# A change to a kernel

A Trainium2 kernel in raw Bass. Each change is traced through the code before it is run; then its result is given, and at the end why.

## The inputs

From the reference program:

~~~python
D_MODEL = 1024
BATCH = 1
SEQ = 1024
DEPTH = 1
N_BRANCHES = 4
BRANCH_WIDTH = D_MODEL // 4
RMS_EPS = 1e-6
CONV_WIDTH = 4
GLA_HEADS = 4
GLA_DV = BRANCH_WIDTH // GLA_HEADS
GLA_DK = GLA_DV // 2
GLA_RANK = 16
GLA_GATE_NORM = 16.0
GLA_CHUNK = 64
GLA_QK_W = GLA_HEADS * GLA_DK
GLA_V_W = GLA_HEADS * GLA_DV
LRU_WIDTH = BRANCH_WIDTH
LRU_BLOCKS = 4
LRU_C = 8.0
DIFF_HEADS = 4
DIFF_DV = BRANCH_WIDTH // DIFF_HEADS
DIFF_DH = DIFF_DV // 2
DIFF_QK_W = DIFF_HEADS * 2 * DIFF_DH
DIFF_V_W = DIFF_HEADS * DIFF_DV
Q_BLOCK = 128
GDN_HEADS = 4
GDN_DK = BRANCH_WIDTH // GDN_HEADS
GDN_DV = BRANCH_WIDTH // GDN_HEADS
GDN_CHUNK = 64
GDN_QK_W = GDN_HEADS * GDN_DK
GDN_V_W = GDN_HEADS * GDN_DV
IN_SPLITS = (GLA_QK_W, GLA_QK_W, GLA_V_W, GLA_V_W, 2 * GLA_RANK,
             LRU_WIDTH, LRU_WIDTH,
             DIFF_QK_W, DIFF_QK_W, DIFF_V_W,
             2 * GDN_QK_W + GDN_V_W, GDN_V_W, 4 * GDN_HEADS)
D_IN = sum(IN_SPLITS)
MEM_LEN = 256
XATTN_HEADS = 4
TOP_K = 2
~~~

The reference program's inputs, by name, type and shape:

~~~text
x: float32 [1, 1024, 1024]
mem: float32 [1, 256, 1024]
mix_norm: float32 [1, 1024]
w_in: float32 [1, 1024, 3120]
gla_lr_up: float32 [1, 2, 16, 128]
gla_lr_bias: float32 [1, 2, 128]
gla_norm: float32 [1, 64]
lru_conv_w: float32 [1, 4, 256]
lru_conv_b: float32 [1, 256]
lru_w_a: float32 [1, 2, 4, 64, 64]
lru_b_a: float32 [1, 2, 256]
lru_w_x: float32 [1, 2, 4, 64, 64]
lru_b_x: float32 [1, 2, 256]
lru_lambda: float32 [1, 2, 256]
diff_lq1: float32 [1, 32]
diff_lk1: float32 [1, 32]
diff_lq2: float32 [1, 32]
diff_lk2: float32 [1, 32]
diff_norm: float32 [1, 64]
gdn_conv_w: float32 [1, 4, 768]
gdn_a_log: float32 [1, 2, 4]
gdn_dt_bias: float32 [1, 2, 4]
gdn_norm: float32 [1, 64]
merge_w: float32 [1, 4, 1024, 1024]
merge_b: float32 [1, 4, 1024]
branch_up: float32 [1, 4, 256, 1024]
mix_out: float32 [1, 1024, 1024]
xattn_norm: float32 [1, 1024]
mem_norm: float32 [1, 1024]
xattn_wq: float32 [1, 1024, 1024]
xattn_wkv: float32 [1, 1024, 2048]
xattn_wo: float32 [1, 1024, 1024]
moe_norm: float32 [1, 1024]
moe_w_group: float32 [1, 1024, 4]
moe_b_group: float32 [1, 4]
moe_w_expert: float32 [1, 1024, 32]
moe_b_expert: float32 [1, 32]
moe_w1: float32 [1, 32, 1024, 512]
moe_w3: float32 [1, 32, 1024, 512]
moe_w2: float32 [1, 32, 512, 1024]
final_norm: float32 [1024]
~~~

## The kernel

This version passes the check below. Parts that the changes do not touch are left out, as marked.

~~~python
import math
from contextlib import ExitStack
import concourse.bass as bass
from concourse import mybir
P = 128
T = 1024
D = 1024
KT = D // P
TT = T // P
NH = 4
WS = 256.0
GSCALE = 1 / 16
NLAND = 4
EARLY = (2, 3, 4, 5)
LATE = (0, 3)
PSCALE = 16.0
NE = 32
NG = 4
GE = NE // NG
DE = D // 2
KE = DE // P
NOV = (2 * T - 1) // P
NBLK = NE + NOV
BATCHES = ((0, 3), (3, 6), (6, 8))
# ... lines 25 to 27 left out
U32 = mybir.dt.uint32
ALU = mybir.AluOpType
ACT = mybir.ActivationFunctionType
AX = mybir.AxisListType
EPS = 1e-6
LN_EXP = "natural_log_exp_and_others"
SILU = "silu_and_others"
GQ, GK, GV, GOG, GLR = 0, 128, 256, 512, 768
LX, LG = 800, 1056
DQ, DK, DV = 1312, 1568, 1824
NQKV, NZ, NBA = 2080, 2848, 3104
C_MERGEB = 0
C_LRB = 32
C_LCW = 34
C_LCB = 42
C_LBA = 44
C_LBX = 48
C_LAM = 52
C_GCW = 56
C_MGAIN = 80
NCOLS = 88
R_GLAN, R_DIFFN, R_GDNN = 0, 64, 128
R_ALOG, R_DTB = 192, 200
R_DL = 208
R_BG, R_BE = 336, 340
NROWS = 372
class Counter:
    def __init__(self, sem, name, known):
        self.sem, self.name, self.n, self.known, self.found = sem, name, 0, known, {}
    def mark(self, *key):
        self.n += 1
        assert key not in self.found, (self.name, key)
        self.found[key] = self.n
        return self.sem, 1
    def at(self, *key):
        if self.known is None:
            return self.sem, 1
        return self.sem, self.known[self.name][key]
    def last(self):
        return self.sem, self.n
def plan_panels(A):
    panels = []
    def kview(w):
        return w.rearrange("(k p) n -> p k n", p=P)
    def add(name, parts, groups):
        nk = max(k0 + s.shape[1] for s, k0, c0 in parts)
        panels.append(dict(name=name, parts=parts, nk=nk, groups=groups))
    w_in = kview(A["w_in"])
    def fm(name, c, n=2):
        return [(name, jt, half) for jt in range(n) for half in range(2)]
    def tm(name):
        return [(name, tp) for tp in range(TT // 2)]
    def proj(name, col, groups):
        add(name, [(w_in[:, :, col:col + 256], 0, 0)], groups)
    def merge(i):
        mw = kview(A["merge_w"][i])
        up = kview(A["branch_up"][i])
        for q in range(4) if i != 3 else LATE:
            pairs = [[(kind, i, 2 * q + jt, half) for half in range(2)] for jt in range(2) for kind in ("gate", "up")]
            if (i, q) != (3, 0):
                pairs = [[pairs[2 * jt][half], pairs[2 * jt + 1][half]] for jt in range(2) for half in range(2)]
            add(f"merge{i}{q}", [(mw[:, :, q * 256:q * 256 + 256], 0, 0), (up[:, :, q * 256:q * 256 + 256], KT, 0)],
                [kind for pair in pairs for kind in pair])
            if (i, q) == (3, 0):
                add("late3", [(up[:, :, 128 * j:128 * j + 256], j - EARLY[0], 0) for j in EARLY[::2]],
                    [("up", 3, j, half) for j in EARLY for half in range(2)])
    def early(*qs):
        for q in qs:
            add(f"early{q}", [(kview(A["merge_w"][3])[:, :, q * 256:q * 256 + 256], 0, 0)],
                [("gate", 3, 2 * q + jt, half) for jt in range(2) for half in range(2)])
# ... lines 98 to 130 left out
    at = [0]
    index = {p["name"]: i for i, p in enumerate(panels)}
    def parts_of(kind):
        return 1 if kind[0] == "up" else 4
# ... lines 135 to 169 left out
    for tt in range(TT // 2):
# ... lines 171 to 227 left out
    for tt in range(TT):
        late += [("norm_tile", "x1", tt)] + [None] * 3
    late += [None] * (64 + 32 + 18 - late.count(None))
    last = 2 * NH - 1
# ... lines 232 to 244 left out
def build(nc, A, out, known):
# ... lines 246 to 256 left out
    with ExitStack() as ctx:
        def sem(name):
            return ctx.enter_context(nc.semaphore(name))
        def counter(name):
            if name not in counters:
                counters[name] = Counter(sem(name), name, known)
            return counters[name]
        SB = ctx.enter_context(nc.sbuf_tensor("arena", [P, 52992], F32))
        PS = ctx.enter_context(nc.psum_tensor("psum", [P, 8, 512], F32))
        def f32(off, *shape):
            n = 1
            for s in shape:
                n *= s
            v = SB[:, off:off + n]
            if len(shape) == 2:
                v = v.rearrange("p (a b) -> p a b", b=shape[1])
            if len(shape) == 3:
                v = v.rearrange("p (a b c) -> p a b c", b=shape[1], c=shape[2])
            return v
        def f16(off, *shape):
            n = 1
            for s in shape:
                n *= s
            v = SB[:, off:off + n // 2].bitcast(F16)
            if len(shape) == 2:
                v = v.rearrange("p (a b) -> p a b", b=shape[1])
            if len(shape) == 3:
                v = v.rearrange("p (a b c) -> p a b c", b=shape[1], c=shape[2])
            return v
        at = [0]
        def take(n):
            at[0] += n
            return at[0] - n
# ... lines 290 to 296 left out
        H = (f16(take(4096), KT, T), f16(take(4096), KT, T))
        H_OFF = at[0] - 8192
        MG_OFF = take(8192)
        merged = f32(MG_OFF, KT, T)
        YP_OFF = take(4096)
        Y = [(f16(YP_OFF + 2048 * s, 2, T), f16(YP_OFF + 2048 * s + 1024, 2, T)) for s in range(2)]
        LAND = [f32(take(512), 2, 256) for _ in range(NLAND)]
        W = [(f16(take(1280), 10, 256), f16(take(1280), 10, 256)) for _ in range(2)]
        SG_OFF = take(2048)
        SG = [f32(SG_OFF + 512 * s, 512) for s in range(4)]
        gain_row = f32(SG_OFF, D)
        BR = take(0)
        BR_N = 52992 - BR
        X = f32(BR + 8192, TT, D)
        MP = (f16(BR, KT, T), f16(BR + 4096, KT, T))
        XH = [f32(BR + 16384 + 1024 * s, D) for s in range(2)]
        SQ = f32(BR + 18432, D)
        XSQ = f32(BR + 4104, D)
        sc0 = small
        def scol(n):
            nonlocal sc0
            sc0 += n
            assert sc0 <= 3840
            return f32(sc0 - n, n)
# ... lines 321 to 328 left out
        MEMT = (f16(MG_OFF, KT, 256), f16(MG_OFF + 1024, KT, 256))
        MEM = f32(YP_OFF, 2, D)
        XK = (f16(MG_OFF + 4096, KT, 256), f16(MG_OFF + 5120, KT, 256))
        XV = (f16(MG_OFF + 6144, 2, D), f16(MG_OFF + 7168, 2, D))
        H2 = H
        XQ = MP
        XO = XQ
        XP = [f32(YP_OFF + 1024 * s, 4, 256) for s in range(2)]
        XPT = [(f16(YP_OFF + 2048 + 1024 * s, 2, 512), f16(YP_OFF + 2560 + 1024 * s, 2, 512)) for s in range(2)]
        o = BR
        LXP = SB[:, o:o + 2056].rearrange("p (a b) -> p a b", b=1028)
        LU = f32(o + 2056, 2, T)
        LG_ = f32(o + 4104, 2, T)
        LHS = f32(o + 6152, 2, T)
        LR_, LI_, LA_, LTH, LM, LXI, LH1 = (f32(o + 8200 + 1024 * j, T) for j in range(7))
        LW = f32(MG_OFF, 8, P)
        GQK = f32(BR, 2, T)
        TA, TB, TC = (f32(BR + 2048 + 1024 * j, T) for j in range(3))
        GS = f32(BR + 2048, 64)
        GUP = f32(BR + 2048 + 64, 64)
        GST = [f32(BR + 5120 + 512 * s, 512) for s in range(2)]
        GBOTH = f32(BR + 8192, TT, 512)
        GO = f32(BR + 6144, TT, 256)
        GOGT = f32(BR + 8192, TT, 256)
        GTMP = f32(BR + 8192 + 2048, TT, 256)
        QT_ = f32(BR + 12288, T)
        KTM = f32(BR + 13312, TT, P)
        GSM = f32(BR + 14336, TT, 256)
        GLRT = f32(BR + 16384, T)
        GVT = f32(BR + 17408, TT, 256)
        LRUP = scol(256)
        g_em, g_ee, g_eem, g_mid, g_end = (scol(TT) for _ in range(5))
        DQT = (f16(BR, 2, T), f16(BR + 1024, 2, T))
        DKT = (f16(BR + 2048, 2, T), f16(BR + 3072, 2, T))
        DVT = (f16(BR + 4096, TT, 256), f16(BR + 5120, TT, 256))
        DO = f32(BR + 6144, TT, 256)
        DWH = f32(BR + 10112, 1920)
        DS = [f32(BR + 12032 + 2048 * s, 2, T) for s in range(2)]
        DAT = [(f16(BR + 16128 + 1024 * s, TT, P), f16(BR + 16640 + 1024 * s, TT, P)) for s in range(2)]
        QSTACK = (f16(BR + 8192, 2, T), f16(BR + 18176, 2, T))
        KSTACK = (f16(YP_OFF, 2, T), f16(YP_OFF + 1024, 2, T))
        DTMP = f32(BR + 16128, TT, 256)
# ... lines 371 to 375 left out
        NQ = f32(BR, 2, T)
        NK = f32(BR + 2048, 2, T)
        NKT = f32(BR + 4096, TT, 256)
        NVT = f32(BR + 6144, TT, 256)
        NO = f32(BR + 8192, TT, 256)
        NS = [f32(BR + 10240 + 256 * d, 2, P) for d in range(2)]
        OFF = ((slice(64, P), slice(0, 64)), (slice(0, 64), slice(64, P)))
        UN = BR + 11776
        LQ_OFF = (UN, YP_OFF + 2048)
        LQ = [f32(o, 2048) for o in LQ_OFF]
        NLT = [[f32(o + 1024 * d, NH, P) for d in range(2)] for o in LQ_OFF]
        NQT = [[f32(o + 1024 * d + 512, NH, P) for d in range(2)] for o in LQ_OFF]
        NX, NY, NZ_ = ([f32(UN + 2048 + 1536 * d + 512 * j, NH, P) for d in range(2)] for j in range(3))
        NKE, NKD, NWK, NQD, NVN = ([f32(UN + 5120 + 1280 * d + 256 * j, 2, P) for d in range(2)] for j in range(5))
        GDIAG = [f32(UN + 5120 + 1024 * b, 32, 32) for b in range(2)]
        XZC = [f32(BR + 10752 + 512 * s, 16, 32) for s in range(2)]
        INV_OFF = (BR + 8192, BR + 2048)
        NU = [f32(o, 32, 32) for o in INV_OFF]
        NUT = [f32(o + 1024, 32, 32) for o in INV_OFF]
        RAW = [SB[:, o:o + 2056].rearrange("p (a b) -> p a b", b=1028) for o in (UN, BR + 8184)]
        RAW_OF = {"nq": RAW[0], "nk": RAW[1], "nv": RAW[0]}
        NVF = f32(UN + 2056, 2, T)
        NSQ = f32(UN + 4104, 2, T)
        NZT = f32(UN, TT, 256)
        NTMP = f32(UN + 2048, TT, 256)
        assert UN + 7680 <= 52992, UN
        NBA_ = scol(128)
# ... lines 403 to 409 left out
        SLOT_OF = (0, 2, 1, 3)
        n_las, n_bes = n_t[2], n_t[3]
        LAS = n_las.rearrange("p (d c h) -> p d c h", d=2, c=TT)
        BES = n_bes.rearrange("p (d c h) -> p d c h", d=2, c=TT)
        BETA = n_beta.rearrange("p (d c h) -> p d c h", d=2, c=TT)
        LAd = n_la.rearrange("p (d c h) -> p d c h", d=2, c=TT)
        EG = n_eg.rearrange("p (k d c h) -> p k d c h", k=3, d=2, c=TT)
        CD = n_cd.rearrange("p (d c t) -> p d c t", d=2, c=TT)
        FIN = {
# ... lines 419 to 426 left out
        YSLOT = {1: 0, 0: 1, 2: 0, 3: 1}
        XLAND = [f32(H_OFF, KT, DE), f32(H_OFF + 4096, KT, DE), f32(H_OFF + 8192, KE, D)]
        XW = [tuple(f16(H_OFF + 12288 + 4096 * m + 2048 * s, *((KT, DE) if m < 2 else (KE, D))) for s in range(2)) for m in range(3)]
        XW_LAST = tuple(f16(H_OFF + 12288 + 2048 * s, KE, D) for s in range(2))
        XR = [f32(H_OFF + 24576 + 1024 * s, D) for s in range(2)]
        GU = f32(H_OFF + 26624, DE)
        GUT = tuple(f16(H_OFF + 27136 + 256 * s, KE, P) for s in range(2))
        assert H_OFF + 27648 <= SG_OFF
        o = SG_OFF + 1024
        WR = f32(o, KT, 36)
        K_INT = f32(o + 288, 88).bitcast(I32)
        K_F = f32(o + 376, 88)
        K_DESC, K_E, K_J, K_TOK = K_F[:, 0:32], K_F[:, 32:64], K_F[:, 64:80], K_F[:, 80:88]
        GATE = f32(o + 464, 2, TT)
        SLOT = f32(o + 480, 2, TT)
        SLOTU = f32(o + 496, 2 * TT).bitcast(U32)
        IDX = f32(o + 512, NBLK).bitcast(U32)
        OVI = f32(o + 561, 17).bitcast(I32)
        f_ss, f_r = f32(o + 580, TT), f32(o + 588, TT)
        K2_INT = f32(o + 600, NBLK + 1 + P).bitcast(I32)
        K2_F = f32(o + 776, NBLK + 1 + P)
        K_BLK, K_ROW = K2_F[:, 0:NBLK + 1], K2_F[:, NBLK + 1:NBLK + 1 + P]
        XT2 = [tuple(f16(BR + 16384 + 1024 * s + 512 * q, KT, P) for q in range(2)) for s in range(2)]
        XN = [f32(H_OFF + 16384 + 1024 * tt, D) for tt in range(TT)]
        WRP = tuple(scol(18 * KT).bitcast(F16).rearrange("p (k n) -> p k n", k=KT) for q in range(2))
        ST16, ONES16 = (scol(P // 2).bitcast(F16) for _ in range(2))
        XT = [tuple(f16(BR + 1024 * s + 512 * q, KT, P) for q in range(2)) for s in range(2)]
        YB = [f32(BR + 2048 + 1024 * s, 2, 512) for s in range(2)]
        SL = f32(BR + 4096, DE)
# ... lines 456 to 458 left out
        OH = f16(o + 1056, 2, TT, NE)
        r_pr = f32(o + 1312, 2 * TT, NE)
        t_tok = f16(o + 1824, 2, TT, NE)
        T_ROW = f16(o + 2080, 2 * TT, P)
        o += 3104
        r_lg, r_g4, r_w4, r_cnt, r_nov, r_inc, r_sb = (f32(o + 32 * j, NE) for j in range(7))
        r_gm, r_gs, r_m1, r_m2, r_x, r_ex, r_wm = (f32(o + 224 + 8 * j, TT) for j in range(7))
# ... lines 466 to 472 left out
        YG = [f32(H_OFF + 8192 * k, TT, D) for k in range(2)]
        XH_OUT = [YG[0][:, tt, :] for tt in range(TT)]
        WSRC = tuple(A[n].rearrange("e (p k) n -> p e k n", p=P) for n in ("w1", "w3", "w2"))
        XH_D, YROWS = A["xhat"], A["yrows"]
        def row_of(which, tt):
            return XH[tt % 2]
        def bc(ap, *shape):
            return ap.broadcast_to(list(shape))
        def heads(ap):
            return bc(ap.unsqueeze(2), P, NH, 64)
        def over(ap, n=NH):
            return bc(ap.unsqueeze(1), P, n, P)
# ... lines 485 to 487 left out
            def wt(c0, c1, k0=0):
                return [lambda k, q=q: w[q][:, k0 + k, c0:c1] for q in range(2)]
            def act(pair, c0, c1):
                return [lambda k, q=q: pair[q][:, k, c0:c1] for q in range(2)]
# ... lines 492 to 517 left out
        N_STACK = 16
# ... lines 519 to 523 left out
        def lo_of(c):
            return (pool_lo if c in pool_chunks else vec_lo).at(c)
        def emptied(g):
            kind = kind_of[g]
            if kind[0] in ("up", "mix", "wo", "wk", "wv", "wq", "dq", "dk", "dv"):
                return counter("vec_evac").at(g)
            return counter("act_evac").at(g)
        late = [n for n, k in enumerate(kind_of) if k[:2] == ("up", 3) and k[2] in EARLY]
        def bank_of(n):
            return PS[:, 2 + late.index(n) % 6 if n in late else n % 2, :]
        def bank_user(n):
            if n in late:
                return late[late.index(n) - 6] if late.index(n) >= 6 else -1
            return max([m for m in range(n) if m not in late and (n - m) % 2 == 0], default=-1)
# ... lines 538 to 543 left out
        def added(n):
            return counter("pool_merge" if kind_of[n][1] == 0 else "vec_merge").at(n)
        def gate_of(n):
            return g_of[("gate",) + kind_of[n][1:]]
        def up_of(n):
            return g_of[("up",) + kind_of[n][1:]]
        early = [n for n in gates if kind_of[n][1] == 3 and kind_of[n][2] in EARLY]
        def early_gate(kind):
            return f32(BR + 4096 * kind[3] + 512 * kind[2], 512)
# ... lines 553 to 555 left out
        N_PAR = 4
# ... lines 557 to 560 left out
        GAINS = ["x", "mem", "x1", "x2"]
# ... lines 562 to 568 left out
        LAST_MM = len(kind_of) - 1
        w_in = [[sem(f"w{n}_in{half}") for half in range(2)] for n in (1, 3, 2)]
        w_hi = [sem(f"w{n}_hi") for n in (1, 3, 2)]
        w_lo = [sem(f"w{n}_lo") for n in (1, 3, 2)]
        rows_in = [sem(f"rows_in{s}") for s in range(2)]
        y_out = [sem(f"y_out{s}") for s in range(2)]
        pe_xt, pe_a1, pe_a3, pe_gt, pe_y = (sem(f"expert_pe_{n}") for n in ("xt", "a1", "a3", "gt", "y"))
        pe_used = (pe_a1, pe_a3, pe_y)
        act_sl, act_xt, act_gt, act_y = (sem(f"expert_act_{n}") for n in ("silu", "xt", "gt", "y"))
        vec_g, vec_xt, vec_gt = (sem(f"expert_vec_{n}") for n in ("g", "xt", "gt"))
        y_in = [sem(f"y_in{tt}") for tt in range(TT)]
        out_done = sem("out_done")
        spare_rows = sem("spare_rows")
        def after(eng, semaphore, value):
            if not (isinstance(value, int) and value <= 0):
                eng.wait_ge(semaphore, value)
        def experts(eng, prologue, period, epilogue):
            prologue()
            period(0, 0, 0)
            period(1, 1, 0)
            with eng.Fori(1, NE // 2 - 1) as n:
                period(2 * n, 0, n)
                period(2 * n + 1, 1, n)
            period(NE - 2, 0, NE // 2 - 1)
            period(NE - 1, 1, NE // 2 - 1)
            epilogue()
        def known_to_be(e, last):
            return isinstance(e, int) and e == last
        def pieces(e, m):
            return XW_LAST if m == 2 and known_to_be(e, NE - 1) else XW[m]
        def half_of(w, half):
            n = w.shape[1] // 2
            return w[:, half * n:half * n + n, :]
        def make_hi(e, m, half):
            act = nc.scalar
            act.wait_ge(w_in[m][half], 16 * e + 16)
            if m == 2 and known_to_be(e, NE - 1):
                act.wait_ge(pe_a1, NE)
            elif half == 0:
                after(act, pe_used[m], (1, 1, 2)[m] * e)
            nc.scalar.activation(half_of(pieces(e, m)[0], half), half_of(XLAND[m], half), ACT.Copy, scale=WS).then_inc(w_hi[m], 1)
        def make_lo(e, m, half):
            nc.vector.wait_ge(w_hi[m], 2 * e + half + 1)
            hi, lo = pieces(e, m)
            nc.vector.scalar_tensor_tensor(half_of(lo, half), half_of(XLAND[m], half), WS, half_of(hi, half),
                                           ALU.mult, ALU.subtract).then_inc(w_lo[m], 1)
        def beyond(eng, body):
            number = eng.value_load(OVI[0:1, 16:17], min_val=0, max_val=NOV)
            with eng.Fori(0, NOV) as j:
                with eng.If(number > j):
                    body(j + NE, j)
            return number
        @block.tensor
        def _(pe):
            for step in schedule:
# ... lines 624 to 755 left out
                elif what == "diff_qk":
# ... lines 757 to 763 left out
                    for m in range(2):
                        if u:
                            pe.wait_ge(*v.at("max", u - 1, m))
                        for half in range(2):
                            mm = nc.tensor.matmul(PS[:, 2 + 2 * m + half, :], QSTACK[h % 2][:, m, qt * P:qt * P + P],
# ... lines 769 to 1026 left out
            def table_beyond():
                pe.wait_ge(*v.at("table_beyond"))
                for j in range(2 * TT):
                    mm = nc.tensor.matmul(PS[:, 7, 300:300 + NOV], T_ROW[:, j, :], t_blk[:, j, :], start=j == 0, stop=j == 2 * TT - 1)
                mm.then_inc(*q.mark("table_beyond"))
                down(NE - 1)
            def x_tr(e, s, n):
                pe.wait_ge(rows_in[s], 16 * n + 16)
                after(pe, act_xt, 2 * e)
                after(pe, vec_xt, 2 * e)
                xs = XR[s].rearrange("p (q k) -> p k q", k=KT)
                for k in range(KT):
                    tr = nc.tensor.transpose(PS[:, k // 4, (k % 4) * P:(k % 4) * P + P], xs[:, k, :], ident)
                    if k % 4 == 3:
                        tr.then_inc(pe_xt, 1)
            def product(bank, left, right, m, e, columns, done):
                n = right[0].shape[1]
                for k in range(n):
                    if k % (n // 2) == 0:
                        pe.wait_ge(w_lo[m], 2 * e + 1 + 2 * k // n)
                    for a, b in ((0, 0), (0, 1), (1, 0)):
                        mm = nc.tensor.matmul(PS[:, bank, :], left[a][:, k, :], right[b][:, k, columns],
                                              start=k + a + b == 0, stop=(k == n - 1 and a == 1))
                mm.then_inc(done, 1)
            def up(e, s, n):
                pe.wait_ge(act_xt, 2 * e + 2)
                pe.wait_ge(vec_xt, 2 * e + 2)
                after(pe, vec_g, e)
                product(2, XT[s], XW[0], 0, e, slice(0, DE), pe_a1)
                product(3, XT[s], XW[1], 1, e, slice(0, DE), pe_a3)
            def g_tr(e):
                pe.wait_ge(vec_g, e + 1)
                after(pe, vec_gt, e)
                gs = GU.rearrange("p (q k) -> p k q", k=KE)
                for k in range(KE):
                    tr = nc.tensor.transpose(PS[:, 4, k * P:k * P + P], gs[:, k, :], ident)
                tr.then_inc(pe_gt, 1)
            def down(e):
                pe.wait_ge(vec_gt, e + 1)
                after(pe, act_y, 2 * e)
                for half in range(2):
                    product(5 + half, GUT, pieces(e, 2), 2, e, slice(half * 512, half * 512 + 512), pe_y)
            def period(e, s, n):
                up(e, s, n)
                if not known_to_be(e, NE - 1):
                    x_tr(e + 1, 1 - s, n + s)
                if not known_to_be(e, 0):
                    down(e - 1)
                g_tr(e)
            def block_beyond(e, j):
                x_tr(e, 0, j + NE // 2)
                up(e, 0, j + NE // 2)
                g_tr(e)
                down(e)
# ... lines 1081 to 1084 left out
        def _(sp):
# ... lines 1086 to 1150 left out
            def load(e, m, done):
                for half in range(2):
                    sp.wait_ge(w_lo[m], 2 * done - 1 + half)
                    sp.dma_start(half_of(XLAND[m], half).unsqueeze(1), WSRC[m][:, bass.ds(e, 1), half * (KT, KT, KE)[m] // 2:(half + 1) * (KT, KT, KE)[m] // 2])\
                        .then_inc(w_in[m][half], 16)
            def ahead(e, s, n):
                for m in range(2):
                    if not (isinstance(e, int) and e >= NE - 2):
                        load(e + 2, m, e + 2)
                if not (known_to_be(e, 0) or known_to_be(e, NE - 1)):
                    load(e + 1, 2, e + 1)
            def load_beyond(e, j):
                expert = sp.value_load(OVI[0:1, bass.ds(j, 1)], min_val=0, max_val=NE - 1)
                for m in range(3):
                    load(expert, m, e)
            experts(sp, lambda: [load(1, m, 1) for m in range(3)], ahead, lambda: None)
            sp.wait_ge(*counter("vec_route").at("gates"))
            beyond(sp, load_beyond)
            for tt in range(TT):
                sp.wait_ge(*counter("vec_final").at("out", tt))
                sp.dma_start(out[tt * P:tt * P + P, :], XH_OUT[tt]).then_inc(out_done, 16)
            sp.wait_ge(out_done, 16 * TT)
        landed, n_land = {}, [0] * NLAND
        for i, p in enumerate(panels):
            for k in range(0, p["nk"], 2):
                c = chunk0[i] + k // 2
                n_land[c % NLAND] += 16 * sum(k0 <= k < k0 + s.shape[1] for s, k0, c0 in p["parts"])
                landed[c] = n_land[c % NLAND]
        @block.scalar
        def _(act):
            S = nc.scalar
            for step in schedule:
# ... lines 1183 to 1192 left out
                elif what == "evac":
# ... lines 1194 to 1201 left out
                    if name == "gate":
                        slot = gate_no[n] % 2
                        if gate_no[n] >= 2 and gates[gate_no[n] - 2] in early:
                            act.wait_ge(gate_out[slot], 16 * sum(m < n and gate_no[m] % 2 == slot for m in early))
                        elif gate_no[n] >= 2:
                            act.wait_ge(*counter("vec_evac").at(up_of(gates[gate_no[n] - 2])))
# ... lines 1208 to 1462 left out
                elif what == "diff_exp":
# ... lines 1464 to 1467 left out
                    for m in range(2):
                        act.wait_ge(*v.at("max", u, m))
                        S.activation(DS[u % 2][:, m, :], DS[u % 2][:, m, :], ACT.Exp, scale=-1.0,
                                     bias=d_mx[u % 2][:, m:m + 1], accum_out=d_l[u % 2][:, m:m + 1])\
# ... lines 1472 to 1660 left out
            act.wait_ge(*v.at("top_diff"))
            S.activation(r_ex, r_x, ACT.Exp).then_inc(*a.mark("top_exp"))
            S.preload_act_table_set(SILU)
            for m in (1, 2):
# ... lines 1665 to 1668 left out
            def silu(e):
                act.wait_ge(pe_a1, e + 1)
                after(act, vec_g, e)
                S.activation(SL, PS[:, 2, :], ACT.Silu, scale=1 / WS).then_inc(act_sl, 1)
            def x_copy(e, s):
                for half in range(2):
                    act.wait_ge(pe_xt, 2 * e + 1 + half)
                    S.activation(XT[s][0][:, 4 * half:4 * half + 4, :], PS[:, half, :].rearrange("p (k n) -> p k n", k=4),
                                 ACT.Copy).then_inc(act_xt, 1)
            def y_copy(e, s, n):
                after(act, y_out[s], 16 * n)
                for half in range(2):
                    act.wait_ge(pe_y, 2 * e + 1 + half)
                    S.activation(YB[s][:, half, :], PS[:, 5 + half, :], ACT.Copy, scale=1 / (WS * GSCALE)).then_inc(act_y, 1)
                act.wait_ge(act_y, 2 * e + 2)
                S.dma_start(YROWS[bass.ds(e * P, P), :], YB[s].rearrange("p a b -> p (a b)")).then_inc(y_out[s], 16)
            def g_copy(e):
                act.wait_ge(pe_gt, e + 1)
                S.activation(GUT[0], PS[:, 4, :].rearrange("p (k n) -> p k n", k=KE), ACT.Copy).then_inc(act_gt, 1)
# ... lines 1688 to 1706 left out
            def block_beyond(e, j):
                for m in range(3):
                    make_hi(e, m, 0)
                    make_hi(e, m, 1)
                x_copy(e, 0)
                silu(e)
                g_copy(e)
                y_copy(e, 0, j + NE // 2)
# ... lines 1715 to 1719 left out
            for t0, t1 in BATCHES:
                for tt in range(t0, t1):
                    act.wait_ge(*v.at("sum", tt))
                    S.activation(YG[1][:, tt, :], X[:, tt, :], ACT.Square, accum_out=f_ss[:, tt:tt + 1]).then_inc(*a.mark("sq", tt))
                act.wait_ge(*a.last())
                S.activation(f_r[:, t0:t1], f_ss[:, t0:t1], ACT.Ln, scale=1 / D, bias=eps_col).then_inc(*a.mark("ln", t0))
# ... lines 1726 to 1728 left out
        def _(dve):
            V = nc.vector
            def log1p(x, z, q, s, c, key, half=1.0):
                dve.wait_ge(*c.last())
                V.tensor_scalar(z, x, 2.0, None, ALU.add).then_inc(*c.mark(key, "d"))
                dve.wait_ge(*c.last())
                V.reciprocal(z, z).then_inc(*c.mark(key, "r"))
                dve.wait_ge(*c.last())
                V.tensor_tensor(z, z, x, ALU.mult).then_inc(*c.mark(key, "z"))
# ... lines 1738 to 1749 left out
            for step in schedule:
# ... lines 1751 to 1891 left out
                elif what == "lru_pre":
# ... lines 1893 to 1896 left out
                    dve.wait_ge(*v.last())
                    V.tensor_tensor(l_t, lam, l_q, ALU.min).then_inc(*v.mark("nabs"))
                    dve.wait_ge(*counter("act_lru").at("e"))
                    log1p(l_e, l_z, l_q, l_s, v, "log1p")
                    V.tensor_scalar(l_q, lam, -1.0, 0.0, ALU.mult, ALU.max).then_inc(*v.mark("relu"))
                    dve.wait_ge(*v.last())
                    V.tensor_tensor(l_s, l_s, l_q, ALU.add).then_inc(*v.mark("sp"))
# ... lines 1904 to 1949 left out
                elif what == "gla_scan":
# ... lines 1951 to 1953 left out
                    dve.wait_ge(*v.at("z", d))
                    V.scalar_tensor_tensor(TA, TA, 0.0, TB, ALU.max, ALU.add).then_inc(*v.mark("sp", d))
                    dve.wait_ge(*v.last())
                    for c in range(TT):
# ... lines 1958 to 1979 left out
                elif what == "gla_s":
# ... lines 1981 to 2002 left out
                    V.scalar_tensor_tensor(st.rearrange("p (h n) -> p h n", h=NH), PS[:, 2:6, 0:P], 3e38,
                                           over(inc_b if d else inc_f), ALU.min, ALU.mult).then_inc(*v.mark("st", d, i))
                elif what == "gla_o":
                    d, i = step[1:]
# ... lines 2007 to 2056 left out
                elif what == "diff_qk":
# ... lines 2058 to 2060 left out
                    if qt == 0:
                        dve.wait_ge(*a.at("w"))
                        if u:
                            dve.wait_ge(*v.at("max", u - 1, 1))
                        slope = 2.0 ** (-8.0 / NH)
                        V.tensor_scalar(DWH, DWH, slope if h else -slope * 32 ** 0.5, None, ALU.mult).then_inc(*v.mark("wh", h))
                        dve.wait_ge(*v.last())
                    for m in range(2):
# ... lines 2069 to 2072 left out
                        V.tensor_tensor_reduce(out=DS[u % 2][:, m, :], in0=PS[:, 2 + 2 * m:4 + 2 * m, :].rearrange("p a b -> p (a b)"),
                                               in1=DWH[:, 896 - P * qt:896 - P * qt + T], scale=-32 ** -0.5, scalar=3e38,
                                               op0=ALU.add, op1=ALU.min, accum_out=d_mx[u % 2][:, m:m + 1])\
                            .then_inc(*v.mark("max", u, m))
                elif what == "diff_comb":
                    u = step[1]
                    v, a, q = counter("vec_diff"), counter("act_diff"), counter("pe_diff")
                    dve.wait_ge(*a.at("p", u, 1))
                    if u >= 2:
                        dve.wait_ge(*a.at("o", u - 2))
                    V.reciprocal(d_rl[u % 2], d_l[u % 2]).then_inc(*v.mark("rl", u))
                    dve.wait_ge(*v.last())
                    V.scalar_tensor_tensor(d_c[u % 2], d_l[u % 2][:, 0:1], d_rl[u % 2][:, 1:2], d_lam[:, 3:4], ALU.mult, ALU.mult)\
# ... lines 2086 to 2121 left out
                elif what == "gdn_scal":
# ... lines 2123 to 2132 left out
                    dve.wait_ge(*v.last())
                    V.tensor_tensor(n_t[1], n_t[0], n_t[2], ALU.min).then_inc(*v.mark("nabs"))
                    dve.wait_ge(*a.at("e"))
                    log1p(n_t[1], n_t[2], n_t[3], n_la, v, "log1p")
                    V.scalar_tensor_tensor(n_t[0], n_t[0], 0.0, n_la, ALU.max, ALU.add).then_inc(*v.mark("sp"))
                    dve.wait_ge(*v.last())
                    dve.wait_ge(*a.at("al"))
# ... lines 2140 to 2142 left out
                elif what == "gdn_gam":
                    v, a = counter("vec_gdnp"), counter("act_gdnp")
                    dve.wait_ge(*a.at("eg"))
                    for by_slot, by_head in ((n_las, n_la), (n_bes, n_beta)):
                        for u in range(2):
                            V.tensor_copy(by_slot.rearrange("p (a u t) -> p a u t", u=2, t=2)[:, :, u, :],
                                          by_head.rearrange("p (a t u) -> p a t u", t=2, u=2)[:, :, :, u])\
                                .then_inc(*v.mark("slots", by_slot is n_bes, u))
                    for par in range(2):
                        hp = slice(64 * par, 64 * par + 64)
# ... lines 2153 to 2155 left out
                elif what == "gdn_a":
# ... lines 2157 to 2159 left out
                    for d in range(2):
                        c = i if d == 0 else TT - 1 - i
                        B1, B2 = (PS[:, 3 + 3 * d + b, :].rearrange("p (h n) -> p h n", h=NH) for b in range(2))
                        if part == 1:
# ... lines 2164 to 2169 left out
                            BB = PS[:, 3 + 3 * d:5 + 3 * d, :]
# ... lines 2171 to 2175 left out
                elif what == "gdn_inv":
                    b, first_row, next_row = step[1:]
                    v = counter("vec_gdn")
                    U, UT = NU[b], NUT[b]
# ... lines 2180 to 2247 left out
                elif what == "xattn_n":
                    g = step[1]
                    v, a, q = (counter(f"{e}_xattn") for e in ("vec", "act", "pe"))
                    for j in range(2):
                        dve.wait_ge(*a.at("p", g, 2 * j + 1))
                        V.reciprocal(x_l[g % 2][:, 2 * j:2 * j + 2], x_l[g % 2][:, 2 * j:2 * j + 2]).then_inc(*v.mark("rl", g, j))
                        dve.wait_ge(*v.last())
                        V.tensor_tensor(XP[g % 2][:, 2 * j:2 * j + 2, :], XP[g % 2][:, 2 * j:2 * j + 2, :],
# ... lines 2256 to 2275 left out
            NEG = 1e30
            def then(instruction, *key):
                instruction.then_inc(*v.mark(*key))
                dve.wait_ge(*v.last())
            def first(dst, diff, w, n, key):
                then(V.scalar_tensor_tensor(w, diff, 0.0, bc(K_DESC[:, 32 - n:32].unsqueeze(1), P, TT, n), ALU.is_ge, ALU.mult), *key, "weighted")
                then(V.tensor_reduce(r_wm, w, AX.X, ALU.max), *key, "first")
                then(V.tensor_tensor(dst, w, bc(r_wm.unsqueeze(2), P, TT, n), ALU.is_equal), *key, "one")
# ... lines 2284 to 2323 left out
            def slots_and_gates():
# ... lines 2325 to 2334 left out
                then(V.tensor_tensor(r_pos, pos, r_mk, ALU.add), "rank_shifted")
                then(V.scalar_tensor_tensor(r_pos, bc(K_E.unsqueeze(1), P, TT, NE), float(P), r_pos, ALU.mult, ALU.add), "slots")
                then(V.tensor_tensor(by_choice, chosen, bc(r_pos.rearrange("p t e -> p (t e)").unsqueeze(1), P, 2, TT * NE), ALU.mult), "slot_of")
                slots = SLOT.rearrange("p k t -> p (k t)")
                then(V.tensor_reduce(slots, r_pr, AX.X, ALU.add), "slot")
                then(V.tensor_tensor(t_ge, bc(slots.unsqueeze(2), P, 2 * TT, NOV + 1), bc(K_BLK[:, NE:].unsqueeze(1), P, 2 * TT, NOV + 1), ALU.is_ge),
                     "slot_ge")
                then(V.tensor_reduce(t_sum, t_ge[:, :, 0:NOV], AX.X, ALU.add), "slot_block")
                then(V.scalar_tensor_tensor(t_row, t_sum, -float(P), slots, ALU.mult, ALU.add), "slot_row")
                then(V.tensor_scalar(t_row, t_row, -float(P * (NE - 1)), None, ALU.add), "slot_row0")
                dve.wait_ge(*a.at("top_exp"))
                then(V.tensor_copy(SLOTU, slots), "slots_int")
                then(V.tensor_reduce(r_gs, e4, AX.X, ALU.add), "group_sum")
                then(V.tensor_scalar(r_gm, r_ex, 1.0, None, ALU.add), "pair_sum")
                then(V.tensor_tensor(r_gs, r_gs, r_gm, ALU.mult), "sums")
                then(V.reciprocal(GATE[:, 0, :], r_gs), "gate0")
                then(V.tensor_tensor(GATE[:, 1, :], GATE[:, 0, :], r_ex, ALU.mult), "gate1")
                then(V.tensor_tensor(r_cmp, bc(K_J.unsqueeze(2), P, 16, NE), bc(r_inc.unsqueeze(1), P, 16, NE), ALU.is_ge), "ends")
                then(V.tensor_reduce(r_ov[:, 0:16], r_cmp, AX.X, ALU.add), "owners")
                then(V.tensor_copy(r_ov[:, 16:17], r_inc[:, NE - 1:NE]), "number")
                then(V.tensor_copy(OVI, r_ov), "owners_int")
            def rows_beyond():
                then(V.tensor_tensor(T_ROW, bc(K_ROW.unsqueeze(1), P, 2 * TT, P), bc(t_row.unsqueeze(2), P, 2 * TT, P), ALU.is_equal),
                     "slot_row_one")
                then(V.tensor_tensor(t_blk, t_ge[:, :, 0:NOV], t_ge[:, :, 1:NOV + 1], ALU.subtract), "slot_block_one")
                for k in range(2):
                    blk = t_blk[:, k * TT:k * TT + TT, :]
                    then(V.tensor_tensor(blk, blk, bc(K_TOK.unsqueeze(2), P, TT, NOV), ALU.mult), "table_beyond" if k else "table_beyond0")
            def index_beyond():
                dve.wait_ge(*q.at("table_beyond"))
                then(V.tensor_copy(IDX[:, NE:NBLK], PS[:, 7, 300:300 + NOV]), "gates")
            def g_mul(e):
                dve.wait_ge(act_sl, e + 1)
                dve.wait_ge(pe_a3, e + 1)
                after(dve, pe_gt, e)
                V.scalar_tensor_tensor(GU, PS[:, 3, :], GSCALE / WS, SL, ALU.mult, ALU.mult).then_inc(vec_g, 1)
            def x_copy(e, s):
                for half in range(2):
                    dve.wait_ge(act_xt, 2 * e + 1 + half)
                    ks = slice(4 * half, 4 * half + 4)
                    V.tensor_tensor(XT[s][1][:, ks, :], PS[:, half, :].rearrange("p (k n) -> p k n", k=4), XT[s][0][:, ks, :],
                                    ALU.subtract).then_inc(vec_xt, 1)
            def g_copy(e):
                dve.wait_ge(act_gt, e + 1)
                V.tensor_tensor(GUT[1], PS[:, 4, :].rearrange("p (k n) -> p k n", k=KE), GUT[0], ALU.subtract).then_inc(vec_gt, 1)
# ... lines 2380 to 2398 left out
            def first_rows():
                x_copy(0, 0)
                slots_and_gates()
            def block_beyond(e, j):
                for m in range(3):
                    make_lo(e, m, 0)
                    make_lo(e, m, 1)
                x_copy(e, 0)
                g_mul(e)
                g_copy(e)
            experts(dve, first_rows, period, index_beyond)
            beyond(dve, block_beyond)
            v, a = counter("vec_final"), counter("act_final")
            def sums(t0, t1):
                for tt in range(t0, t1):
                    dve.wait_ge(y_in[tt], 32)
                    for k in range(2):
                        V.scalar_tensor_tensor(X[:, tt, :], YG[k][:, tt, :], GATE[:, k, tt:tt + 1], X[:, tt, :], ALU.mult, ALU.add)\
                            .then_inc(*v.mark(*(("sum", tt) if k else ("sum0", tt))))
                        if k == 0:
                            dve.wait_ge(*v.last())
            def results(t0, t1):
                dve.wait_ge(*a.at("r", t0))
                for tt in range(t0, t1):
                    V.scalar_tensor_tensor(XH_OUT[tt], X[:, tt, :], f_r[:, tt:tt + 1], gain_row, ALU.mult, ALU.mult)\
                        .then_inc(*v.mark("out", tt))
            dve.wait_ge(gain_in, 16 * (len(GAINS) + 1))
            sums(*BATCHES[0])
            for b in range(1, len(BATCHES)):
                sums(*BATCHES[b])
                results(*BATCHES[b - 1])
            results(*BATCHES[-1])
        @block.gpsimd
        def _(pool):
            G = nc.gpsimd
            c = counter("pool_const")
            def select(dst, src, pattern, base, ch, op, fill, key):
                G.affine_select(out=dst, in_=src, compare_op=op, fill=fill, base=base, pattern=pattern, channel_multiplier=ch)\
                    .then_inc(*c.mark(*key))
# ... lines 2438 to 2441 left out
            ZERO_ROW = f32(YP_OFF, D)
# ... lines 2443 to 2466 left out
            for d in range(2):
                for lv in (5,):
                    B = 2 ** lv
# ... lines 2470 to 2476 left out
            for step in schedule:
# ... lines 2478 to 2520 left out
                elif what == "mm" and kind_of[gid[step[1], step[2]]] == ("nq", 0, 0) and step[3] == 0:
                    po = counter("pool_gdnp")
                    pool.wait_ge(*counter("pe_diff").at("tr", NH * TT - 1, 1))
                    pool.wait_ge(*counter("vec_diff").at("max", NH * TT - 1, 1))
                    G.memset(RAW[0][:, :, 0:2], 0.0).then_inc(*po.mark("pad0"))
                    G.memset(RAW[0][:, :, 2 + T:4 + T], 0.0).then_inc(*po.mark("pad"))
# ... lines 2527 to 2552 left out
                    def spread(dst, of, d):
                        src = XZC[s][:, 8 * of + 4 * d:8 * of + 4 * d + 4, :]
                        return G.tensor_tensor(dst.rearrange("p h (b c) -> p h b c", b=4), bc(src.unsqueeze(2), P, NH, 4, 32),
                                               bc(blk_of.unsqueeze(1).unsqueeze(3), P, NH, 4, 32), ALU.mult)
# ... lines 2557 to 2590 left out
            pool.wait_ge(*v.at("index"))
            for e in range(NE):
                after(pool, pe_xt, 2 * (e - 1))
                G.indirect_dma_start(XR[e % 2], None, XH_D, bass.IndirectOffsetOnAxis(IDX[:, e:e + 1], 0)).then_inc(rows_in[e % 2], 16)
            pool.wait_ge(*v.at("gates"))
            number = pool.value_load(OVI[0:1, 16:17], min_val=0, max_val=NOV)
            pool.wait_ge(y_out[1], 16 * NE // 2)
            pool.wait_ge(y_out[0], 16 * NE // 2)
            with pool.If(number > 0):
                for j in range(NOV):
                    with pool.If(number > j):
                        G.indirect_dma_start(XR[0], None, XH_D, bass.IndirectOffsetOnAxis(IDX[:, NE + j:NE + j + 1], 0)).then_inc(rows_in[0], 16)
                        pool.wait_ge(y_out[0], 16 * NE // 2 + 16 * (j + 1))
            for tt in range(TT):
                for k in range(2):
                    G.indirect_dma_start(YG[k][:, tt, :], None, YROWS, bass.IndirectOffsetOnAxis(SLOTU[:, k * TT + tt:k * TT + tt + 1], 0))\
                        .then_inc(y_in[tt], 16)
    return {n: k.found for n, k in counters.items()}
def pack_small(inputs, np):
    cols = np.zeros((P, NCOLS), np.float32)
    cols[:, C_MGAIN:C_MGAIN + KT] = inputs["moe_norm"][0].reshape(KT, P).T
    cols[:, C_MERGEB:C_MERGEB + 32] = inputs["merge_b"][0].reshape(4 * KT, P).T
    cols[:, C_LRB:C_LRB + 2] = inputs["gla_lr_bias"][0].T
    cols[:, C_LCW:C_LCW + 8] = inputs["lru_conv_w"][0].reshape(4, 2, P).transpose(2, 1, 0).reshape(P, 8)
    cols[:, C_LCB:C_LCB + 2] = inputs["lru_conv_b"][0].reshape(2, P).T
    cols[:, C_LBA:C_LBA + 4] = inputs["lru_b_a"][0].reshape(4, P).T
    cols[:, C_LBX:C_LBX + 4] = inputs["lru_b_x"][0].reshape(4, P).T
    cols[:, C_LAM:C_LAM + 4] = inputs["lru_lambda"][0].reshape(4, P).T
    cols[:, C_GCW:C_GCW + 24] = inputs["gdn_conv_w"][0].reshape(4, 6, P).transpose(2, 1, 0).reshape(P, 24)
    rows = np.concatenate([
        inputs["gla_norm"][0], inputs["diff_norm"][0], inputs["gdn_norm"][0], inputs["gdn_a_log"][0].ravel(),
        inputs["gdn_dt_bias"][0].ravel(), inputs["diff_lq1"][0], inputs["diff_lk1"][0], inputs["diff_lq2"][0],
        inputs["diff_lk2"][0], inputs["moe_b_group"][0], inputs["moe_b_expert"][0]])
    lru_w = np.zeros((P, 8, P), np.float32)
    for d in range(2):
        for gate, name in enumerate(("lru_w_a", "lru_w_x")):
            for b in range(4):
                s = slice(64 * (b % 2), 64 * (b % 2) + 64)
                lru_w[s, 4 * d + 2 * gate + b // 2, s] = inputs[name][0, d, b]
    lr_up = np.zeros((32, 256), np.float32)
    for d in range(2):
        lr_up[16 * d:16 * d + 16, P * d:P * d + P] = inputs["gla_lr_up"][0, d]
    router_w = np.concatenate([inputs["moe_w_group"][0], inputs["moe_w_expert"][0]], axis=1)
    gains = np.stack([inputs["mix_norm"][0], inputs["mem_norm"][0], inputs["xattn_norm"][0], inputs["moe_norm"][0], inputs["final_norm"]])
    return {"cols": cols, "rows": rows, "lru_w": lru_w, "lr_up": lr_up, "gains": gains, "router_w": router_w}
def kernel(**inputs):
# ... lines 2637 to 2646 left out
    def program(known):
        nc = _bacc.Bacc("TRN2", target_bir_lowering=False, num_devices=1)
        A = {n[3:-5]: nc.dram_tensor(n, v.shape, mybir.dt.from_np(v.dtype), kind="ExternalInput").ap()
             for n, v in arrays.items()}
        out = nc.dram_tensor("out_0_dram", (1, T, D), F32, kind="ExternalOutput").ap()
        A["gdn_lq"] = nc.dram_tensor("gdn_lq", (TT, P, 2048), F32, kind="Internal").ap()
        A["early_gates"] = nc.dram_tensor("early_gates", (2 * len(EARLY), P, 512), F32, kind="Internal").ap()
        A["gdn_diag"] = nc.dram_tensor("gdn_diag", (2, 32, 4096), F32, kind="Internal").ap()
        A["gdn_inv"] = nc.dram_tensor("gdn_inv", (2, 2, 32, 4096), F32, kind="Internal").ap()
        A["xhat"] = nc.dram_tensor("xhat", (T, D), F32, kind="Internal").ap()
        A["yrows"] = nc.dram_tensor("yrows", (NBLK * P, D), F32, kind="Internal").ap()
        return nc, build(nc, A, out[0], known)
# ... lines 2659 to 2662 left out
~~~

## The check

Each version is built for the chip and then run in the instruction-level simulator with its race detector on. The run must end, and the outputs must be finite and agree with the reference within bounds. A version can fail by a data race, a semaphore race, a deadlock, NaN or inf, wrong values, a read of memory that it has not written, or a refusal by the build. The simulator fills memory that was never written with NaN and refuses most reads of bytes that still belong to an earlier tile.

## Change 1, to the kernel above

~~~diff
--- before.py
+++ after.py
@@ -443,6 +443,8 @@
         IDX = f32(o + 512, NBLK).bitcast(U32)
         OVI = f32(o + 561, 17).bitcast(I32)
         f_ss, f_r = f32(o + 580, TT), f32(o + 588, TT)
+        SLOT_SORTED, swapped = f32(o + 580, 2, TT), SLOT[:, 1, :]
+        SLOT_EARLY = f32(o + 580, TT).bitcast(U32)
         K2_INT = f32(o + 600, NBLK + 1 + P).bitcast(I32)
         K2_F = f32(o + 776, NBLK + 1 + P)
         K_BLK, K_ROW = K2_F[:, 0:NBLK + 1], K2_F[:, NBLK + 1:NBLK + 1 + P]
@@ -579,6 +581,8 @@
         y_in = [sem(f"y_in{tt}") for tt in range(TT)]
         out_done = sem("out_done")
         spare_rows = sem("spare_rows")
+        low_again = sem("low_rows_again")
+        low_in = [sem(f"low_rows_in{tt}") for tt in range(TT)]
         def after(eng, semaphore, value):
             if not (isinstance(value, int) and value <= 0):
                 eng.wait_ge(semaphore, value)
@@ -1165,6 +1169,8 @@
                     load(expert, m, e)
             experts(sp, lambda: [load(1, m, 1) for m in range(3)], ahead, lambda: None)
             sp.wait_ge(*counter("vec_route").at("gates"))
+            for tt in range(TT):
+                sp.wait_ge(low_in[tt], 16)
             beyond(sp, load_beyond)
             for tt in range(TT):
                 sp.wait_ge(*counter("vec_final").at("out", tt))
@@ -2343,12 +2349,24 @@
                 then(V.scalar_tensor_tensor(t_row, t_sum, -float(P), slots, ALU.mult, ALU.add), "slot_row")
                 then(V.tensor_scalar(t_row, t_row, -float(P * (NE - 1)), None, ALU.add), "slot_row0")
                 dve.wait_ge(*a.at("top_exp"))
-                then(V.tensor_copy(SLOTU, slots), "slots_int")
+                then(V.tensor_tensor(SLOT_SORTED[:, 0, :], SLOT[:, 0, :], SLOT[:, 1, :], ALU.min), "slot_low")
+                then(V.tensor_tensor(SLOT_SORTED[:, 1, :], SLOT[:, 0, :], SLOT[:, 1, :], ALU.max), "slot_high")
+                then(V.tensor_copy(SLOTU, SLOT_SORTED.rearrange("p k t -> p (k t)")), "slots_int")
+                then(V.tensor_tensor(swapped, SLOT[:, 0, :], SLOT[:, 1, :], ALU.is_gt), "swapped")
+                then(V.tensor_scalar(SLOT[:, 0, :], SLOT_SORTED[:, 0, :], float(P * (NE - 1) - 1), None, ALU.min), "slot_early")
+                then(V.tensor_copy(SLOT_EARLY, SLOT[:, 0, :]), "slots_early_int")
                 then(V.tensor_reduce(r_gs, e4, AX.X, ALU.add), "group_sum")
                 then(V.tensor_scalar(r_gm, r_ex, 1.0, None, ALU.add), "pair_sum")
                 then(V.tensor_tensor(r_gs, r_gs, r_gm, ALU.mult), "sums")
-                then(V.reciprocal(GATE[:, 0, :], r_gs), "gate0")
-                then(V.tensor_tensor(GATE[:, 1, :], GATE[:, 0, :], r_ex, ALU.mult), "gate1")
+                then(V.reciprocal(r_gs, r_gs), "gate0")
+                then(V.tensor_tensor(r_gm, r_gs, r_ex, ALU.mult), "gate1")
+                then(V.tensor_tensor(GATE[:, 0, :], r_gm, swapped, ALU.mult), "low_of_1")
+                then(V.tensor_tensor(GATE[:, 1, :], r_gs, swapped, ALU.mult), "high_of_0")
+                then(V.tensor_scalar(swapped, swapped, -1.0, 1.0, ALU.mult, ALU.add), "not_swapped")
+                then(V.tensor_tensor(r_gs, r_gs, swapped, ALU.mult), "low_of_0")
+                then(V.tensor_tensor(r_gm, r_gm, swapped, ALU.mult), "high_of_1")
+                then(V.tensor_tensor(GATE[:, 0, :], GATE[:, 0, :], r_gs, ALU.add), "gate_low")
+                then(V.tensor_tensor(GATE[:, 1, :], GATE[:, 1, :], r_gm, ALU.add), "gate_high")
                 then(V.tensor_tensor(r_cmp, bc(K_J.unsqueeze(2), P, 16, NE), bc(r_inc.unsqueeze(1), P, 16, NE), ALU.is_ge), "ends")
                 then(V.tensor_reduce(r_ov[:, 0:16], r_cmp, AX.X, ALU.add), "owners")
                 then(V.tensor_copy(r_ov[:, 16:17], r_inc[:, NE - 1:NE]), "number")
@@ -2411,18 +2429,20 @@
             v, a = counter("vec_final"), counter("act_final")
             def sums(t0, t1):
                 for tt in range(t0, t1):
-                    dve.wait_ge(y_in[tt], 32)
-                    for k in range(2):
-                        V.scalar_tensor_tensor(X[:, tt, :], YG[k][:, tt, :], GATE[:, k, tt:tt + 1], X[:, tt, :], ALU.mult, ALU.add)\
-                            .then_inc(*v.mark(*(("sum", tt) if k else ("sum0", tt))))
-                        if k == 0:
-                            dve.wait_ge(*v.last())
+                    dve.wait_ge(y_in[tt], 16)
+                    V.scalar_tensor_tensor(X[:, tt, :], YG[1][:, tt, :], GATE[:, 1, tt:tt + 1], YG[0][:, tt, :], ALU.mult, ALU.add)\
+                        .then_inc(*v.mark("sum", tt))
             def results(t0, t1):
                 dve.wait_ge(*a.at("r", t0))
                 for tt in range(t0, t1):
                     V.scalar_tensor_tensor(XH_OUT[tt], X[:, tt, :], f_r[:, tt:tt + 1], gain_row, ALU.mult, ALU.mult)\
                         .then_inc(*v.mark("out", tt))
             dve.wait_ge(gain_in, 16 * (len(GAINS) + 1))
+            for tt in range(TT):
+                dve.wait_ge(low_in[tt], 16)
+                V.scalar_tensor_tensor(YG[0][:, tt, :], YG[0][:, tt, :], GATE[:, 0, tt:tt + 1], X[:, tt, :], ALU.mult, ALU.add)\
+                    .then_inc(*v.mark("low", tt))
+            dve.wait_ge(*v.last())
             sums(*BATCHES[0])
             for b in range(1, len(BATCHES)):
                 sums(*BATCHES[b])
@@ -2594,17 +2614,33 @@
                 G.indirect_dma_start(XR[e % 2], None, XH_D, bass.IndirectOffsetOnAxis(IDX[:, e:e + 1], 0)).then_inc(rows_in[e % 2], 16)
             pool.wait_ge(*v.at("gates"))
             number = pool.value_load(OVI[0:1, 16:17], min_val=0, max_val=NOV)
+            pool.wait_ge(y_out[1], 16 * (NE // 2 - 1))
+            pool.wait_ge(y_out[0], 16 * NE // 2)
+            for m in range(2):
+                pool.wait_ge(w_lo[m], 2 * NE)
+                pool.wait_ge(w_hi[m], 2 * NE)
+            for tt in range(TT):
+                G.indirect_dma_start(YG[0][:, tt, :], None, YROWS[0:P * (NE - 1), :], bass.IndirectOffsetOnAxis(SLOT_EARLY[:, tt:tt + 1], 0))\
+                    .then_inc(low_in[tt], 16)
             pool.wait_ge(y_out[1], 16 * NE // 2)
-            pool.wait_ge(y_out[0], 16 * NE // 2)
             with pool.If(number > 0):
                 for j in range(NOV):
                     with pool.If(number > j):
                         G.indirect_dma_start(XR[0], None, XH_D, bass.IndirectOffsetOnAxis(IDX[:, NE + j:NE + j + 1], 0)).then_inc(rows_in[0], 16)
                         pool.wait_ge(y_out[0], 16 * NE // 2 + 16 * (j + 1))
+                pool.wait_ge(*counter("vec_final").at("low", TT - 1))
+                for tt in range(TT):
+                    G.indirect_dma_start(YG[0][:, tt, :], None, YROWS, bass.IndirectOffsetOnAxis(SLOTU[:, tt:tt + 1], 0)).then_inc(low_again, 16)
+                pool.wait_ge(low_again, 16 * TT)
+                po = counter("pool_final")
+                for tt in range(TT):
+                    G.tensor_scalar(YG[0][:, tt, :], YG[0][:, tt, :], GATE[:, 0, tt:tt + 1], None, ALU.mult).then_inc(*po.mark("scaled", tt))
+                    pool.wait_ge(*po.last())
+                    G.tensor_tensor(YG[0][:, tt, :], YG[0][:, tt, :], X[:, tt, :], ALU.add).then_inc(*po.mark("low", tt))
+                pool.wait_ge(*po.last())
             for tt in range(TT):
-                for k in range(2):
-                    G.indirect_dma_start(YG[k][:, tt, :], None, YROWS, bass.IndirectOffsetOnAxis(SLOTU[:, k * TT + tt:k * TT + tt + 1], 0))\
-                        .then_inc(y_in[tt], 16)
+                G.indirect_dma_start(YG[1][:, tt, :], None, YROWS, bass.IndirectOffsetOnAxis(SLOTU[:, TT + tt:TT + tt + 1], 0))\
+                    .then_inc(y_in[tt], 16)
     return {n: k.found for n, k in counters.items()}
 def pack_small(inputs, np):
     cols = np.zeros((P, NCOLS), np.float32)
~~~

### Trace

1. The diff, hunk by hunk.
- Names: `SLOT_SORTED` is 16 words at o+580, `swapped` is `SLOT[:, 1, :]`, and `SLOT_EARLY` is 8 uint32 words at o+580.
- Semaphores: `low_again` and eight `low_in[tt]`.
- SP: waits `low_in[tt] >= 16` for all tt before `beyond(sp, load_beyond)`.
- DVE `slots_and_gates`: sorted slots go to `SLOTU`, a clamped low slot goes to `SLOT_EARLY`, and the gates are exchanged to match.
- DVE final: a "low" pass over `YG[0]`; `sums` becomes one instruction that waits for 16.
- Pool: an early gather into `YG[0]`, a repeat under `number > 0`, then a gather of `YG[1]` alone.

2. Space at o+580. NOV = 2047//128 = 15 and NBLK = 47, so IDX ends at 559 and OVI at 578. `SLOT_SORTED` covers 580..595, and `K2_INT` starts at 600. The new names at o+580 overlap `f_ss` (580..587) and `f_r` (588..595). Could ACT's Square write `f_ss` while a DMA still reads `SLOT_EARLY`? ACT waits for `v.at("sum", tt)`. DVE reaches the first sum only after waiting for every `low_in[tt]`, so all eight early gathers are finished. Closed.

3. Slot arithmetic. "slot_low" and "slot_high" write both halves of `SLOT_SORTED`, and `SLOTU` takes them. "swapped" then reads SLOT[0] and SLOT[1] and writes over SLOT[1] at the same addresses. "slot_early" writes SLOT[0] from the sorted low half, and only then does `SLOT_EARLY` overwrite that half. Each `then` waits on `v.last()`, which the Trainium skill's VectorE page requires for a same-engine read after write. The printed readers of the old `slots` (`t_ge`, `t_row`) come earlier; `rows_beyond` reads `t_row`. Part of `slots_and_gates` is left out, but it lies before these lines.

4. Gates. r_gs becomes g0 and r_gm = g0·r_ex = g1.
- With swapped = 0: GATE0 = 0 + g0 and GATE1 = 0 + g1.
- With swapped = 1: GATE0 = g1 + 0 and GATE1 = g0 + 0.

"high_of_0" reads r_gs before "low_of_0" changes it, and r_gm is likewise read first. The values match the sorted slots.

5. Clamp. `P * (NE - 1) - 1` = 3967. If nothing overflows, a token's two distinct experts lie in blocks 0..31, so the lower is at most block 30 and its slot at most 3967: the clamp changes nothing. A low slot of 3968 or more needs expert 31 together with an overflow block, which means number > 0; the repeat with `SLOTU` then replaces it. The read stays inside `YROWS[0:P * (NE - 1), :]`.

6. Are rows 0..3967 written before the early gather? Even experts 0..30 give y_out[0] = 16·16 = 256. Odd experts 1..29 give y_out[1] = 16·15 = 240. Both are waited for. Could part of expert 31's increments make up 240? `y_copy` waits `y_out[s] >= 16 * n`, which with n = 15 is 240, before issuing that DMA. So 240 means fifteen full completions, and expert 31 writes rows 3968..4095, outside the slice. ACT's `period` is left out, but these waits sit inside the printed `y_copy`.

7. Does the early gather hit live weights? `YG[0]` is H_OFF..H_OFF+8191, which is exactly `XLAND[0]` and `XLAND[1]`. Pool waits for w_lo[0..1] ≥ 64 and w_hi[0..1] ≥ 64. `make_lo` for e = 31, half 1 waits w_hi ≥ 64 and then brings w_lo to 64, so both readers have ended; the hi pass itself waited for the load. `XW_LAST` begins at H_OFF+12288, inside `YG[1]`, and that gather still waits y_out[1] ≥ 256, after `down(31)`.

8. With number > 0 the next writer of those bytes is `load_beyond`. SP waits for all eight `low_in`, each a full 16 from a single DMA, so overflow loads follow the gather. w_hi and w_lo cannot grow past 64 before that, because `make_hi` needs a new load.

9. Path number = 0. DVE skips `beyond`, waits `low_in[tt]`, computes YG0·GATE0 + X into `YG[0]`, then waits `v.last()` (8). Pool gathers `YG[1]` with y_in = 16 per tile. "sum" writes GATE1·YG1 + YG0 into X. The old 32 and the "sum0" mark go together; ACT's printed wait uses only "sum".

10. Path number > 0. Overflow loads overwrite `YG[0]`. DVE's "low" pass then computes on weights: are those values harmful? The weights are finite, the result goes only to `YG[0]`, and X is unchanged. DVE has already waited through w_hi on every load, so its write does not meet one. Pool waits "low" for tile 7, re-gathers with all slots, and waits low_again ≥ 128, the full total of eight DMAs. It scales, waits, adds X and waits. The y_in DMAs come afterwards, so DVE's write to X[tt] follows pool's read. The wait between the two Pool operations meets the GPSIMD page's rule about consecutive instructions.

11. Cycle check. Pool waits for DVE's "low" only after serving all overflow row gathers and their y_out. DVE's "low" needs `low_in`, issued earlier, and `gain_in`, whose issuing lines are left out. SP's `low_in` wait needs pool's early gather, which needs y_out up to expert 30 and weights up to expert 31; SP issues all those loads before it. No cycle appears.

12. Operands. Pool's `tensor_scalar` and `tensor_tensor` use fp32 SBUF only, with GATE as a [P,1] scalar; no PSUM is touched. The offsets are a uint32 column like `SLOTU`. GATE, `SLOTU` and `SLOT_EARLY` precede the "gates" mark that pool waits for. The ten printed semaphores plus one counter are a small growth; the total cannot be formed.

13. Output reuse. `results` writes `YG[0]` only after ACT's "r", which follows the sums of that batch that read it; ACT's Square writes `YG[1][tt]` only after "sum" tt.

14. Weighing: no fault follows from the printed lines. The riskiest new access is the early gather into `YG[0]` over the landing buffers while expert 31 is still finishing. It is closed by `pool.wait_ge(w_lo[m], 2 * NE)` before it and `sp.wait_ge(low_in[tt], 16)` after it. What remains uncertain is left-out code and builder acceptance of the Pool operations. The forecast is a pass.

Verdict before the run: it passes the check (chance of passing: 86 in 100).

### Result

The version passed the check. It also gave the right result on a Trainium2 chip.

## Why change 1 passed

A near version failed with a semaphore race:

~~~text
SemaphoreRace: Pool (I-18887) increments semaphore 174:y_in0 from 16 to 32 and is not ordered after SP (I-11940)'s wait for it >= 16, which can be met by Pool (I-18687) (incremented it to 16) and also by this update: on hardware the wait may pass after either.
~~~

From that version to this one (the hunks that bear on the fault; 2 others are left out):

~~~diff
--- before.py
+++ after.py
@@ -582,4 +583,5 @@
         spare_rows = sem("spare_rows")
         low_again = sem("low_rows_again")
+        low_in = [sem(f"low_rows_in{tt}") for tt in range(TT)]
         def after(eng, semaphore, value):
             if not (isinstance(value, int) and value <= 0):
@@ -1169,5 +1171,5 @@
             sp.wait_ge(*counter("vec_route").at("gates"))
             for tt in range(TT):
-                sp.wait_ge(y_in[tt], 16)
+                sp.wait_ge(low_in[tt], 16)
             beyond(sp, load_beyond)
             for tt in range(TT):
@@ -2426,5 +2430,5 @@
             def sums(t0, t1):
                 for tt in range(t0, t1):
-                    dve.wait_ge(y_in[tt], 32)
+                    dve.wait_ge(y_in[tt], 16)
                     V.scalar_tensor_tensor(X[:, tt, :], YG[1][:, tt, :], GATE[:, 1, tt:tt + 1], YG[0][:, tt, :], ALU.mult, ALU.add)\
                         .then_inc(*v.mark("sum", tt))
@@ -2436,5 +2440,5 @@
             dve.wait_ge(gain_in, 16 * (len(GAINS) + 1))
             for tt in range(TT):
-                dve.wait_ge(y_in[tt], 16)
+                dve.wait_ge(low_in[tt], 16)
                 V.scalar_tensor_tensor(YG[0][:, tt, :], YG[0][:, tt, :], GATE[:, 0, tt:tt + 1], X[:, tt, :], ALU.mult, ALU.add)\
                     .then_inc(*v.mark("low", tt))
@@ -2617,6 +2621,6 @@
                 pool.wait_ge(w_hi[m], 2 * NE)
             for tt in range(TT):
-                G.indirect_dma_start(YG[0][:, tt, :], None, YROWS, bass.IndirectOffsetOnAxis(SLOTU[:, tt:tt + 1], 0))\
-                    .then_inc(y_in[tt], 16)
+                G.indirect_dma_start(YG[0][:, tt, :], None, YROWS[0:P * (NE - 1), :], bass.IndirectOffsetOnAxis(SLOT_EARLY[:, tt:tt + 1], 0))\
+                    .then_inc(low_in[tt], 16)
             pool.wait_ge(y_out[1], 16 * NE // 2)
             with pool.If(number > 0):
~~~

The riskiest place is the early gather into `YG[0]`: SP and DVE must learn that it landed while Pool later posts a second set of increments. In this version each semaphore has one producer and one total: `low_in[tt]` takes 16 from the early gather, `y_in[tt]` takes 16 from the `YG[1]` gather, and `sp.wait_ge(low_in[tt], 16)` can be met in one way only.

The near version used `y_in[tt]` for both. Its SP line was `sp.wait_ge(y_in[tt], 16)`, and its DVE low pass waited on the same value. Pool raised `y_in0` from 16 to 32 without ordering that update after SP's wait or after the early gather's increment, so the wait could pass after either update. The message names exactly this: Pool (I-18887), SP (I-11940), Pool (I-18687). Pool's wait on "low" stands only under `number > 0`. There "low" comes after the overflow blocks, whose loads SP issues after its wait, so it would order SP as well as DVE; with `number` at 0 nothing printed orders the late gather after SP's wait or after the early gather's increment.

The rule that decides fits the message: a wait must not be reachable by a later increment that is ordered neither after the wait nor after the increments that the wait counted. The DMA page warns similarly about two DMAs in flight that share one semaphore.

The early gather also changed its source to `YROWS[0:P * (NE - 1), :]`, which excludes the 128 rows that expert 31 may still be writing. The near version ran with the full `YROWS` source, and the message shown for it is the semaphore race; what that source would cause by itself is not shown.

The trace in hindsight. The forecast was right. Steps 8 and 9 decided it: each `low_in` is "a full 16 from a single DMA", and `y_in` gets 16 per tile. The trace never asked outright whether a second increment could meet SP's wait; those facts close it.

Step 5 is false in "needs expert 31 together with an overflow block": a token with both choices in overflow blocks also has a low slot of 3968 or more. `number > 0` still holds.

Step 12 is false in "ten printed semaphores plus one counter": `low_again` and eight `low_in` make nine, plus one counter.

The pass settles step 14's doubt about acceptance of the Pool operations. Steps 3, 6 and 11 leave omitted lines open.

To carry over. When one DMA stream is split into an early and a late part, check for every engine that waits on the early count whether the late increments on the same semaphore are ordered after that wait or after the early increments.
